# A change to a kernel

A Trainium2 kernel in raw Bass. Each change is traced through the code before it is run; then its result is given, and at the end why.

## The inputs

From the reference program:

~~~python
D_MODEL = 1024
BATCH = 1
SEQ = 1024
DEPTH = 2
GRID_W = 64
CTX_LEN = 256
ROPE_BASE = 10000.0
A_HEADS = 4
A_DQK = D_MODEL // (8 * A_HEADS)
A_DV = 2 * A_DQK
A_WIDTH = A_HEADS * A_DV
A_QK = A_HEADS * 2 * A_DQK
Q_BLOCK = 128
B_HEADS = 4
B_DK = D_MODEL // (4 * B_HEADS)
B_DV = D_MODEL // (4 * B_HEADS)
B_WIDTH = B_HEADS * B_DV
B_QK = B_HEADS * B_DK
RET_CHUNK = 128
RET_LOG_GAMMA = tuple(math.log(1.0 - 2.0 ** (-5 - h)) for h in range(B_HEADS))
C_GROUPS = 4
C_WIDTH = D_MODEL // 4
C_GW = C_WIDTH // C_GROUPS
POOL_WINDOWS = (2, 4, 8, 16)
D_WIDTH = D_MODEL // 4
CONV_K = 31
MIX_WIDTH = A_WIDTH + B_WIDTH + C_WIDTH + D_WIDTH
D_FF = ((8 * D_MODEL + 3 * 256 - 1) // (3 * 256)) * 256
COL_SIZES = (A_QK, A_WIDTH, B_QK, B_WIDTH, A_QK, B_QK, B_WIDTH, B_WIDTH, C_WIDTH, 2 * D_WIDTH)
CTX_COLS = A_QK + A_WIDTH + B_QK + B_WIDTH
IN_COLS = sum(COL_SIZES)
kernel_name = 'hybrid_diffusion_parallel_groups'
_drawn_inputs = setup_inputs
def setup_inputs(seed: int = 0) -> dict:
    key = jax.random.key(seed)
    ks = jax.random.split(key, 28)
    L, D = DEPTH, D_MODEL
    def nrm(k, shape, s):
        return jax.random.normal(k, shape, jnp.float32) * s
    def gain(k, shape):
        return 1.0 + 0.1 * jax.random.normal(k, shape, jnp.float32)
    return {
        'x': nrm(ks[0], (BATCH, SEQ, D), 1.0),
        'c': nrm(ks[1], (BATCH, D), 1.0),
        'ctx': nrm(ks[2], (BATCH, CTX_LEN, D), 1.0),
        'c_ctx': nrm(ks[3], (D,), 1.0),
        'w_ada': nrm(ks[4], (L, D, 6 * D), 0.5 * D ** -0.5),
        'b_ada': nrm(ks[5], (L, 6 * D), 0.02),
        'g_pre_mix': gain(ks[6], (L, D)),
        'g_post_mix': gain(ks[7], (L, D)),
        'g_pre_ffn': gain(ks[8], (L, D)),
        'g_post_ffn': gain(ks[9], (L, D)),
        'w_in': nrm(ks[10], (L, D, IN_COLS), D ** -0.5),
        'w_out': nrm(ks[11], (L, MIX_WIDTH, D), MIX_WIDTH ** -0.5),
        'lam_q1': nrm(ks[12], (L, A_DQK), 0.1),
        'lam_k1': nrm(ks[13], (L, A_DQK), 0.1),
        'lam_q2': nrm(ks[14], (L, A_DQK), 0.1),
        'lam_k2': nrm(ks[15], (L, A_DQK), 0.1),
        'g_subln': gain(ks[16], (L, A_DV)),
        'w_pool': nrm(ks[17], (L, C_GROUPS, C_GW, C_GW), C_GW ** -0.5),
        's_pool': 0.5 + 0.1 * jax.random.normal(ks[18], (L, C_WIDTH), jnp.float32),
        'conv_w': nrm(ks[19], (L, CONV_K, 1, D_WIDTH), CONV_K ** -0.5),
        'conv_b': nrm(ks[20], (L, D_WIDTH), 0.02),
        'conv_ln_g': gain(ks[21], (L, D_WIDTH)),
        'conv_ln_b': nrm(ks[22], (L, D_WIDTH), 0.02),
        'w_conv_out': nrm(ks[23], (L, D_WIDTH, D_WIDTH), D_WIDTH ** -0.5),
        'w_ffn_gate': nrm(ks[24], (L, D, D_FF), D ** -0.5),
        'w_ffn_up': nrm(ks[25], (L, D, D_FF), D ** -0.5),
        'w_ffn_down': nrm(ks[26], (L, D_FF, D), D_FF ** -0.5),
    }
def setup_inputs(seed=0):
    import zlib
    import numpy as np
    out = dict(_drawn_inputs(seed))
    spreads = {}
    factors = {'lam_q1': 26.857,
     'lam_k1': 5.361,
     'lam_q2': 8.0,
     'lam_k2': 200.0,
     'conv_b': 8.0,
     'conv_ln_g': 2.724,
     'conv_ln_b': 35.899,
     'g_subln': 3.816,
     's_pool': 3.522}
    for name, (base, spread) in spreads.items():
        noise = np.random.default_rng([zlib.crc32(name.encode()), seed]).standard_normal(out[name].shape)
        drawn = base * np.exp(spread * noise) if base else spread * noise
        out[name] = jnp.asarray(drawn.astype(out[name].dtype))
    for name, factor in factors.items():
        out[name] = (out[name] * factor).astype(out[name].dtype)
    return out
~~~

## The kernel

This version passes the check below. Parts that the changes do not touch are left out, as marked.

~~~python
import math
from contextlib import ExitStack
import numpy as np
import concourse.bass as bass
from concourse import mybir
ALU = mybir.AluOpType
ACT = mybir.ActivationFunctionType
AX = mybir.AxisListType
F32 = mybir.dt.float32
F16 = mybir.dt.float16
P = 128
D = 1024
# ... lines 13 to 15 left out
TOK = CTX + LAT
NTILE = TOK // P
CT = CTX // P
DFF = 2816
NF = DFF // P
FPARTS = (8, 6, 8)
NIN = 22
HA, DQ, DV = 4, 32, 64
HB, DK = 4, 64
TAPS, HALF = 31, 15
PADW = HALF + CTX + HALF + LAT + HALF
# ... lines 27 to 29 left out
H, U, G, Y = 0, 8, 16, 24
# ... lines 31 to 50 left out
        last = l == LAYERS - 1
        for first in (1, 3):
# ... lines 53 to 79 left out
def build(nc, a, out):
    with ExitStack() as ctx:
        def sb(name, shape, dt=F32):
            return ctx.enter_context(nc.sbuf_tensor(name, shape, dt))
        def sem(name):
            return ctx.enter_context(nc.semaphore(name))
        R = sb("R", [P, 32, TOK])
        X = sb("X", [P, 4 * PADW])
        stage = sb("stage", [P, 2, KD, P])
        whi = sb("whi", [P, 2, KD, P], F16)
        wlo = sb("wlo", [P, 2, KD, P], F16)
        ident = sb("ident", [P, P])
        ones = sb("ones", [P, P])
        perm = sb("perm", [P, P])
        SW = sb("SW", [P, 768])
        T = sb("T", [P, 1024])
        small = sb("small", [P, LAYERS, SM_W])
        vec = sb("vec", [P, LAYERS, 3, 2, 2, KD])
# ... lines 98 to 104 stand in the diff
        epsv = tiny[:, 1:3]
        smax = tiny[:, 4:8].rearrange("p (b c) -> p b c", b=2)
        nbias = tiny[:, 8:12].rearrange("p (b c) -> p b c", b=2)
        den = tiny[:, 12:16].rearrange("p (b c) -> p b c", b=2)
        beta = tiny[:, 24:26]
        st8 = sb("st8", [P, 4, 8])
        rl, rinv = st8[:, 3, 0:4], st8[:, 3, 4:8]
        PS = ctx.enter_context(nc.psum_tensor("PS", [P, 8, 512], F32))
        R16 = R[:, :, :].rearrange("p r t -> p (r t)").bitcast(F16).rearrange("p (r t) -> p r t", r=32)
# ... lines 114 to 116 left out
        def hlr(row, n, part, c0, w):
            return R16[:, row:row + n, bass.ds(part * TOK + c0, w)]
# ... lines 119 to 125 left out
        def half_row(row, part, c0, c1, l):
            a0, a1 = next(h for h in halves(l) if h[0] <= c0 < h[1])
            at = 2 * a0 + part * (a1 - a0) - a0
            return R16[:, row, at + c0:at + c1]
# ... lines 130 to 132 left out
        def vv(l, kind, norm, stream, d):
            return vec[:, l, kind, norm, stream, d:d + 1]
        def xrow(i):
            return X[:, i * PADW:i * PADW + TOK]
# ... lines 137 to 143 stand in the diff
        Kst = R16[:, G:G + 4, :].rearrange("p r t -> p (r t)").rearrange("p (h t) -> p h t", h=8)
        Qst = R16[:, G + 4:G + 8, :].rearrange("p r t -> p (r t)").rearrange("p (h t) -> p h t", h=8)
        RB = R[:, 18:20, :].rearrange("p r t -> p (r t)")
        dmask = RB[:, 0:1024].rearrange("p (d h c) -> p d h c", d=2, h=HB)
# ... lines 148 to 150 left out
        states = X[:, 2 * PADW:2 * PADW + 2 * NTILE * P].rearrange("p (d t c) -> p d t c", d=2, c=P)
        Sf, Sb = states[:, 0], states[:, 1]
        vw_fwd = SW[:, 0:512]
        KV_BANKS = ((7, 4), (5, 2))
# ... lines 155 to 163 stand in the diff
        PER_LAYER = dict(
            cd_tab=64, pads_zero=1, glu=2, conv=TAPS * 4, pooled=2, pool_ps=6, pool_hi=6, pool_done=6,
            mean_ps=1, centered=2, cd_sq=2, var_ps=1, ln_root=1, zed=2, zed_tanh=2, silu=2, pw_ps=6, pw_hi=6, pw_done=6,
            b_tab=32, gate_tanh=4, roped_ps=12, roped=12, d_tab=16,
            states_zero=1, tr_ps=NTILE, v_tok=NTILE, k_tok=NTILE, vw=NTILE, kv_ps=NTILE, state=NTILE - 1, kv_fwd=NTILE - 1,
            state_fwd=NTILE - 1,
# ... lines 170 to 176 stand in the diff
        S |= {n: sem(n) for n in PER_LAYER}
        ada_landed = [sem(f"ada_landed{i}") for i in range(KD)]
        w_landed = [sem(f"w_landed{j}") for j in range(2)]
        ffn_ring_landed = [sem(f"ffn_ring_landed{j}") for j in range(2)]
# ... lines 181 to 187 stand in the diff
        VALUE_BANKS = (1, 4, 2, 5)
        def arow(i):
            return (R[:, Y + i, :], xrow(i - 2), R[:, U + i - 4, :])[i // 2]
        def arow16(i, c0, c1):
            return R16[:, Y + i, c0:c1] if i < 2 else X16[:, 2 * PADW * (i - 2) + c0:2 * PADW * (i - 2) + c1]
        def rope_chunks(l):
            return [(row, c0, c1) for row in (G, G + 1, G + 4, G + 5) for c0, c1 in spans(0 if row < G + 4 else first_tok(l))]
        def rope_turn(l, i):
            return list(enumerate(rope_chunks(l)))[2 * i:2 * i + 2]
# ... lines 197 to 200 left out
        def at(name, l):
            return PER_LAYER[name] * l
# ... lines 203 to 256 left out
        def key_groups(nk):
            return [(g, min(4, nk - g)) for g in range(0, nk, 4)]
        def turned(p, w):
            return PS[:, 6, 0:w] if p < 2 else PSF[:, 1536 + TOK:1536 + TOK + w]
        def WTb(h, p):
            return wtb[3] if p == 0 and h % 2 else wtb[p]
        def back(r, h, n):
            return (r, h - n) if h >= n else (r - 1, HA + h - n)
        ADA_FIRST = 2 * KD
        SUM_AT = 9
# ... lines 267 to 275 stand in the diff
        ADA_F0 = ada0(1) - ADA_FFN
        ffn_ring = [T[:, :], X[:, 0:1024]]
        def pairs(eng, n, body, start=0):
            for i in range(2 * start):
# ... lines 280 to 287 left out
        def _(sp):
# ... lines 289 to 300 left out
            def modulation(i, j):
                sp.wait_ge(S["ada_used"], i + (ADA_F0 - 1))
                sp.dma_start(ffn_ring[j].rearrange("p (k m) -> p k m", k=KD),
                             a["w_ada"][bass.ds(i + ADA_F0, 1)].rearrange("a p k m -> p (a k) m")
                             ).then_inc(ffn_ring_landed[j], 16)
# ... lines 306 to 320 left out
            for l in range(LAYERS):
# ... lines 322 to 327 left out
                for j in range(2):
                    sp.dma_start(R[:, Y + j, :], a["cnt"][j]).then_inc(S["cd_tab"], 16)
                sp.dma_start(SW[:, :], a["swb"][l]).then_inc(S["cd_tab"], 16)
# ... lines 331 to 336 left out
                sp.wait_ge(S["tr_ps"], at("tr_ps", l) + NTILE)
                sp.dma_start(RB[:, 0:1024], a["dmask"]).then_inc(S["d_tab"], 16)
                sp.wait_ge(S["yb_done"], at("yb_done", l) + NTILE - first_tok(l) // P)
                for j in range(2):
                    sp.dma_start(xrow(2 + j), a["ropeA"][j]).then_inc(S["a_tab"], 16)
                sp.dma_start(SW[:, 0:704], a["stk"]).then_inc(S["a_tab"], 16)
# ... lines 343 to 386 left out
        def _(pe):
            mm = nc.tensor.matmul
            def gemm_unit(u, j, K, row0, t0, rows_from=None, t1=TOK, half_of=None):
# ... lines 390 to 392 left out
                def products(k, c0, c1):
                    for q, (w, part) in enumerate(((whi, 0), (whi, 1), (wlo, 0))):
                        row = hl(row0 + k, part, c0, c1) if half_of is None else half_row(row0 + k, part, c0, c1, half_of)
# ... lines 396 to 408 left out
            def gemm(u0, n, K, row0, t0, then=lambda i, j, r: None, rows_from=None, t1=TOK, half_of=None):
                def body(i, j, r):
                    first = isinstance(i, int) and i == 0
# ... lines 412 to 439 left out
            def ffn_modulation(i, j, turn):
                pe.wait_ge(ffn_ring_landed[j], 16 * turn + 16)
                for k in range(KD):
                    last = mm(PSF[:, bass.ds(2 * i + 3072, 2)], ffn_ring[j][:, k * P:(k + 1) * P], csil[:, k, :],
                              start=(k == 0), stop=(k == KD - 1))
                last.then_inc(S["ada_used"], 1)
            def attend(l, run, t_first, nt, nk):
                s = lambda n: S[f"{n}_{run}{l}"]
                groups = key_groups(nk)
                NG, keys = len(groups), nk * P
                def scores(r, h, c):
                    n = 4 * r + h
# ... lines 452 to 458 stand in the diff
                                  Kst[:, 2 * h + c, k0:k1], start=True, stop=True)
                    last.then_inc(s("scores"), 1)
                def turn(r, h, p):
                    n = 4 * r + h
                    k0, m = groups[p]
                    if p == 0:
                        pe.wait_ge(s("w"), n + 1)
# ... lines 466 to 472 stand in the diff
                                                   Wt[h % 2][:, (k0 + i) * P:(k0 + i + 1) * P], ident[:, :])
                    last.then_inc(s("wt_ps"), 1)
# ... lines 475 to 493 stand in the diff
                            last = mm(PSF[:, bass.ds(2 * ADA_PER[l] * r + (ADA_COL + 2 * i), 2)],
                                      ring[j][:, k * P:(k + 1) * P], csil[:, k, :], start=(k == 0), stop=(k == KD - 1))
# ... lines 496 to 504 stand in the diff
                def tile(r, first=False, last=False):
                    for h in range(HA):
                        two = h >= 2 or not first
# ... lines 508 to 526 stand in the diff
                    with pe.Fori(1, nt - 1) as r:
                        tile(r)
                tile(nt - 1, last=True)
                for h in (HA - 2, HA - 1):
                    if h == HA - 1:
# ... lines 532 to 539 stand in the diff
            for i in range(ADA_FIRST):
                if i == SUM_AT:
                    per_token(0)
                    spread(0)
                pe.wait_ge(ada_landed[i % KD], 16 * (i // KD + 1))
                for k in range(KD):
                    last = mm(PSF[:, 3072 + 2 * i:3074 + 2 * i], R[:, G + i, k * P:(k + 1) * P],
                              csil[:, k, :], start=(k == 0), stop=(k == KD - 1))
                last.then_inc(S["ada_used"], 1)
            for l in range(LAYERS):
# ... lines 550 to 557 left out
                for i in range(6):
                    gemm_unit(u0 + 10 + i, i % 2, KD, U, t0)
                    for m, (row, c0, c1) in rope_turn(l, i):
                        pe.wait_ge(S["slot_free"], u0 + (8 if row < G + 4 else 12))
# ... lines 562 to 627 left out
                def inner_scores(t):
                    if t == tq:
                        pe.wait_ge(S["state"], at("state", l) + NTILE - 1)
                        pe.wait_ge(S["kv_fwd"], at("kv_fwd", l) + NTILE - 1)
# ... lines 632 to 673 left out
                pe.wait_ge(S["yb_sum"], at("yb_sum", l) + NTILE - tq)
# ... lines 675 to 696 left out
                for t in range(NTILE):
                    if t >= 4:
                        pe.wait_ge(S["vt_done"], at("vt_done", l) + t - 3)
# ... lines 700 to 702 left out
                    last.then_inc(S["vt_ps"], 1)
                for n in ("stk_act", "stk_dve"):
                    pe.wait_ge(S[n], at(n, l) + len(stacks(l)) // 2)
                pe.wait_ge(S["vt_done"], at("vt_done", l) + NTILE)
                for run, t_first, nt, nk in attend_runs(l):
                    attend(l, run, t_first, nt, nk)
                    pe.wait_ge(S[f"ot_done_{run}{l}"], nt)
# ... lines 710 to 716 left out
                for q, nf, h, a0, a1, done in ffn_passes(l):
# ... lines 718 to 727 left out
                    pe.wait_ge(S["ffn_lo"], at("ffn_lo", l) + done + nf)
# ... lines 729 to 745 left out
        def _(act):
            A = nc.scalar.activation
            own = Chain(act, S["act_own"])
            def hi_part(v, j, K):
# ... lines 750 to 752 left out
                A(whi[:, j, 0:K, :], stage[:, j, 0:K, :], ACT.Copy, scale=WS).then_inc(S["w_hi"], 1)
# ... lines 754 to 764 left out
            def spread_out(k):
                inst, a0, a1 = STEPS[k]
                act.wait_ge(S["spread"], k + 1)
                A(xrow(1)[:, a0:a1], PSF[:, spread_to(k):spread_to(k) + a1 - a0], ACT.Copy).then_inc(S["inv"], 1)
            def square_row(d):
                return xrow(2 + d % 2 if d else 0)
            def square_of_h(k, d):
# ... lines 772 to 777 left out
                A(square_row(d)[:, a0:a1], R[:, H + d, a0:a1], ACT.Square).then_inc(S["h_sq_ready"], 1)
            def modulated(k, d):
# ... lines 780 to 782 left out
                row = wrow(d)
# ... lines 784 to 800 left out
            def attend(l, run, t_first, nt, nk):
                s = lambda n: S[f"{n}_{run}{l}"]
                groups = key_groups(nk)
                NG, keys = len(groups), nk * P
                def exps(r, h, c):
                    n = 4 * r + h
                    act.wait_ge(s("nbias"), 2 * n + (c + 1))
                    if not (isinstance(r, int) and n < 2):
# ... lines 809 to 844 stand in the diff
            act.wait_ge(S["smalls"], 64)
            A(T[:, 768:784], csil[:, :, :].rearrange("p k s -> p (k s)"), ACT.Tanh, scale=0.5).then_inc(S["c_tanh"], 1)
            act.wait_ge(S["lam_dots"], 1)
            A(lamv[:, 4:8], lamv[:, 0:4], ACT.Exp).then_inc(S["lam_exp"], 1)
            act.wait_ge(S["h_in"], 16 * KD)
            for d in range(KD):
                if d >= 3:
                    act.wait_ge(S["h_sq_used"], d - 2)
                A(square_row(d), R[:, H + d, :], ACT.Square).then_inc(S["h_sq_ready"], 1)
# ... lines 854 to 859 left out
            for l in range(LAYERS):
# ... lines 861 to 888 left out
                for j in range(2):
                    act.wait_ge(S["centered"], at("centered", l) + j + 1)
                    A(xrow(j)[:, t0:], R[:, Y + 6 + j, t0:], ACT.Square).then_inc(S["cd_sq"], 1)
                act.wait_ge(S["var_ps"], at("var_ps", l) + 1)
                A(xrow(2)[:, t0:], slot(1, t0), ACT.Sqrt, scale=1.0 / 256, bias=epsv[:, 1:2]).then_inc(S["ln_root"], 1)
                pool_hi(2, 4)
                for j in range(2):
                    act.wait_ge(S["zed"], at("zed", l) + j + 1)
                    A(xrow(j)[:, t0:], R[:, Y + 6 + j, t0:], ACT.Tanh, scale=0.5).then_inc(S["zed_tanh"], 1)
# ... lines 898 to 913 left out
                for i in range(NTILE):
                    act.wait_ge(S["tr_ps"], at("tr_ps", l) + i + 1)
                    A(vtok[:, B_ORDER[i], :], PS[:, (6, 3)[i % 2], 0:256], ACT.Copy).then_inc(S["v_tok"], 1)
                    if i >= 2:
                        act.wait_ge(S["kv_ps"], at("kv_ps", l) + i - 1)
                    A(T[:, (i % 2) * 256:(i % 2) * 256 + 256], PS[:, (6, 3)[i % 2], 256:512], ACT.Copy).then_inc(S["k_tok"], 1)
# ... lines 920 to 923 left out
                act.wait_ge(S["kv_ps"], at("kv_ps", l) + NTILE)
# ... lines 925 to 929 left out
                for n in range(NTILE - tq):
# ... lines 931 to 935 left out
                    A(SW[:, 0:512], ysum[n % 2], ACT.Square).then_inc(S["y_sq"], 1)
                for n in (NTILE - tq - 2, NTILE - tq - 1):
                    gated_hi(n)
                for v in range(A_UNITS):
# ... lines 940 to 942 left out
                    if v < 4:
                        tr = 0 if v < 2 else t0
                        A(arow(v)[:, tr:TOK], slot(v % 2, tr), ACT.Copy, scale=UNS * XS).then_inc(S["slot_free"], 1)
                    elif v == 5:
                        for j in range(2):
                            A(arow(4 + j), slot(j), ACT.Copy, scale=UNS * XS).then_inc(S["slot_free"], 1)
                    for m, (i, c0, c1) in enumerate(rotary(l)):
                        if i == v - 1:
                            act.wait_ge(S["rot"], at("rot", l) + m + 1)
                            A(arow16(i, 2 * c0, c0 + c1), T[:, 512:512 + c1 - c0], ACT.Copy).then_inc(S["rot_hi"], 1)
                for n, (m, i, j, c0, c1) in enumerate(stacks(l)):
                    if n % 2 == 0:
                        act.wait_ge(S["stk_ps"], at("stk_ps", l) + n + 1)
                        A((Kst, Qst)[i // 2][:, 4 * (i % 2) + j, c0:c1], PS[:, STACK_BANKS[n % 4], 0:c1 - c0],
# ... lines 957 to 964 stand in the diff
                last_q = len(FPARTS) - 1
                k1, k3 = step_of(4 * l + 1, 0), step_of(4 * l + 3, 0)
                def y_square(inst, half, i, src, scale):
# ... lines 968 to 971 left out
                    A(square_row(i)[:, b0:b1], src, ACT.Square, scale=scale).then_inc(S["y_sq_ready"], 1)
                for half, (b0, b1) in enumerate(halves(l)):
                    for i in range(KD):
# ... lines 975 to 980 left out
                        A(R[:, U + i, b0:b1], slot(i % 2, b0, b1), ACT.Copy, scale=UNS).then_inc(S["slot_free"], 1)
                for q, nf, h, a0, a1, done in ffn_passes(l):
                    def ffn_evac(i, j, r):
                        if j == 0:
                            act.wait_ge(S["slot_free"], i + (unit0(l, "gu", q, h) - 1))
                            A(xrow(1)[:, a0:a1], slot(0, a0, a1), ACT.Tanh, scale=UNS * 0.5).then_inc(S["g_tanh"], 1)
                        else:
                            act.wait_ge(S["slot_free"], i + (unit0(l, "gu", q, h) + 1))
                            A(hlr(G + r, 1, 0, a0, a1 - a0) if isinstance(r, int) else
                              R16[:, bass.ds(G + r, 1), a0:a1], xrow(3)[:, a0:a1], ACT.Copy).then_inc(S["ffn_hi"], 1)
# ... lines 991 to 998 left out
                    def down_evac(i, j, r):
                        if q == 0:
                            A(R[:, bass.ds(Y + i, 1), t0:], slot(j, t0), ACT.Copy, scale=UNS).then_inc(S["slot_free"], 1)
# ... lines 1002 to 1023 left out
        def _(dve):
            TS, TT, STT = nc.vector.tensor_scalar, nc.vector.tensor_tensor, nc.vector.scalar_tensor_tensor
            RED = nc.vector.tensor_reduce
            own = Chain(dve, S["dve_own"])
            def lo_part(v, j, K):
                dve.wait_ge(S["w_hi"], v + 1)
                STT(wlo[:, j, 0:K, :], stage[:, j, 0:K, :], WS, whi[:, j, 0:K, :],
                    ALU.mult, ALU.subtract).then_inc(S["w_lo"], 1)
# ... lines 1032 to 1041 left out
            def inverse_root(k):
# ... lines 1043 to 1045 left out
                TS(per_tok[:, 0, 0:n], PS[:, 7, 0:n], 1.0 / D, 1e-6, ALU.mult, ALU.add).then_inc(S["mean_sq"], 1)
# ... lines 1047 to 1061 left out
            def low_row(k, d):
# ... lines 1063 to 1067 left out
                TT(lo, wrow(d)[:, a0:a1], hi, ALU.subtract).then_inc(S["u_done"], 1)
# ... lines 1069 to 1103 left out
            def attend(l, run, t_first, nt, nk):
                s = lambda n: S[f"{n}_{run}{l}"]
                groups = key_groups(nk)
                NG, keys = len(groups), nk * P
                def maxima(r, h, c):
                    n = 4 * r + h
                    dve.wait_ge(s("scores"), 2 * n + (c + 1))
                    own.link(RED(smax[:, h % 2, c:c + 1], slot(c)[:, 0:keys], AX.X, ALU.max))
                    if not (isinstance(r, int) and n < 2):
# ... lines 1113 to 1123 stand in the diff
                    d1, d2 = den[:, h % 2, 0:1], den[:, h % 2, 1:2]
                    TS(rl[:, h:h + 1], d1, XS, None, ALU.mult)
                    own.link(nc.vector.reciprocal(beta[:, 1:2], d2))
                    own.link(STT(beta[:, 0:1], d1, lamv[:, 10 + l:11 + l], beta[:, 1:2], ALU.mult, ALU.mult))
                    if not (isinstance(r, int) and n < 2):
                        dve.wait_ge(s("wt_ps"), NG * n - NG)
                    STT(Wt[h % 2][:, 0:keys], P2[h % 2][:, 0:keys], beta[:, 0:1], P1[h % 2][:, 0:keys],
                        ALU.mult, ALU.add).then_inc(s("w"), 1)
# ... lines 1132 to 1139 stand in the diff
                    own.link(RED(st8[:, 0, 0:4], AO[:, 1, :, :], AX.X, ALU.add))
                    TS(st8[:, 1, 0:4], st8[:, 0, 0:4], 1.0 / DV, 1e-5, ALU.mult, ALU.add).then_inc(s("o_var"), 1)
                def out_norm(r):
                    dve.wait_ge(s("o_pow"), r + 1)
                    if not (isinstance(r, int) and r == 0):
                        dve.wait_ge(s("ot_ps"), r)
                    TT(AO[:, 2, :, :], AO[:, 0, :, :], st8[:, 2, 0:4].rearrange("p (h e) -> p h e", e=1).to_broadcast([P, HA, DV]),
# ... lines 1147 to 1182 stand in the diff
            def modulation(group, first, n, col):
                dve.wait_ge(S["ada_used"], first + n)
                dve.wait_ge(S["b_ada"], 16 * group + 16)
                mod = T[:, 384:384 + 2 * n]
                own.link(TT(mod.rearrange("p (m s) -> p m s", s=2), PSF[:, col:col + 2 * n].rearrange("p (m s) -> p m s", s=2),
                            bada[:, 0:n].rearrange("p (m s) -> p m s", s=1).to_broadcast([P, n, 2]), ALU.add))
                for b in range(n // KD):
                    l, m = divmod(first // KD + b, 6)
                    norm, kind = divmod(m, 3)
                    src = mod[:, 2 * KD * b:2 * KD * (b + 1)].rearrange("p (d s) -> p s d", s=2)
                    gain = sm(l, "g_post" if kind == 2 else "g_pre", KD * norm, KD).rearrange(
                        "p (s d) -> p s d", s=1).to_broadcast([P, 2, KD])
                    if kind == 0:
                        last = TS(vec[:, l, 1, norm], src, XS, None, ALU.mult)
                    elif kind == 1:
                        own.link(STT(vec[:, l, 0, norm], src, 1.0, gain, ALU.add, ALU.mult))
                        last = TS(vec[:, l, 0, norm], vec[:, l, 0, norm], XS, None, ALU.mult)
                    else:
                        last = TT(vec[:, l, 2, norm], src, gain, ALU.mult)
                last.then_inc(S["vec_ready"], 1)
# ... lines 1203 to 1205 left out
            RED(lamv[:, 0:4], T[:, 256:384].rearrange("p (m e) -> p m e", m=4), AX.X, ALU.add).then_inc(S["lam_dots"], 1)
# ... lines 1207 to 1214 left out
            own.link(TT(lamv[:, 8:10], e2[:, :, 0], e2[:, :, 1], ALU.subtract))
            own.link(TT(lamv[:, 14:16], s2[:, :, 0], s2[:, :, 1], ALU.max))
            for l in range(LAYERS):
                own.link(TS(lamv[:, 10 + l:11 + l], lamv[:, 8 + l:9 + l], -1.0, -LAM_INIT[l], ALU.mult, ALU.add))
                own.link(TS(sm(l, "g_sub"), sm(l, "g_sub"), XS * (1.0 - LAM_INIT[l]), None, ALU.mult))
                own.link(TS(sm(l, "s_pool", 0, 2), sm(l, "s_pool", 0, 2), XS, None, ALU.mult))
# ... lines 1221 to 1226 stand in the diff
            for l in range(LAYERS):
                t0 = first_tok(l)
                sp0 = spans(t0)
                u0 = unit0(l, "in")
                NS = len(segs(l))
                def gated_input(j):
                    dve.wait_ge(S["slot_free"], u0 + (2, 6)[j])
                    for p0, c0, n in segs(l):
                        last = STT(Xpad[:, j, p0:p0 + n], Gpad[:, j, p0:p0 + n], 1.0, Xpad[:, j, p0:p0 + n],
# ... lines 1236 to 1239 left out
                def tap(j, n):
                    for x, (p0, c0, w) in enumerate(segs(l)):
# ... lines 1242 to 1244 left out
                        if isinstance(n, int) and n == 0:
                            TS(acc, src, wv, sm(l, "conv_b", j), ALU.mult, ALU.add).then_inc(S["conv"], 1)
                        else:
                            dve.wait_ge(S["conv"], at("conv", l) + j * TAPS * NS + NS * n + (x + 1 - NS))
                            STT(acc, src, wv, acc, ALU.mult, ALU.add).then_inc(S["conv"], 1)
# ... lines 1250 to 1264 left out
                for i in range(6):
# ... lines 1266 to 1269 left out
                    else:
                        dve.wait_ge(S["gate_tanh"], at("gate_tanh", l) + i - 1)
                        STT(R[:, G + 4 + i, t0:], R[:, G + 4 + i, t0:], 1.0, slot(i % 2, t0),
                            ALU.add, ALU.mult).then_inc(S["slot_free"], 1)
                    for m, (row, c0, c1) in rope_turn(l, i):
# ... lines 1275 to 1277 left out
                        TT(R[:, row, c0:c1], R[:, row, c0:c1], T[:, 0:c1 - c0], ALU.add).then_inc(S["roped"], 1)
                        dve.wait_ge(S["roped"], at("roped", l) + m + 1)
                def pool_out(n0, n1):
                    for n in range(n0, n1):
                        j, (c0, c1) = n // len(sp0), sp0[n % len(sp0)]
                        dve.wait_ge(S["pool_hi"], at("pool_hi", l) + n + 1)
                        STT(hl(Y + 4 + j, 1, c0, c1), PS[:, 6 + n % 2, 0:c1 - c0], sm(l, "s_pool", j),
                            hl(Y + 4 + j, 0, c0, c1), ALU.mult, ALU.subtract).then_inc(S["pool_done"], 1)
                dve.wait_ge(S["mean_ps"], at("mean_ps", l) + 1)
                for j in range(2):
                    acc = R[:, Y + 6 + j, t0:]
                    STT(acc, slot(0, t0), -1.0 / 256, acc, ALU.mult, ALU.add).then_inc(S["centered"], 1)
# ... lines 1290 to 1293 left out
                for j in range(2):
                    acc = R[:, Y + 6 + j, t0:]
                    own.link(TT(acc, acc, xrow(2)[:, t0:], ALU.mult))
                    TS(acc, acc, sm(l, "ln_g", j), sm(l, "ln_b", j), ALU.mult, ALU.add).then_inc(S["zed"], 1)
                pool_out(2, 4)
                for j in range(2):
                    dve.wait_ge(S["zed_tanh"], at("zed_tanh", l) + j + 1)
                    STT(xrow(j)[:, t0:], xrow(j)[:, t0:], 1.0, R[:, Y + 6 + j, t0:],
                        ALU.add, ALU.mult).then_inc(S["silu"], 1)
                pool_out(4, 2 * len(sp0))
                for e in range(2):
                    for c, (c0, c1) in enumerate(sp0):
                        n = e * len(sp0) + c
                        dve.wait_ge(S["pw_hi"], at("pw_hi", l) + n + 1)
                        STT(hl(Y + 6 + e, 1, c0, c1), PS[:, n, 0:c1 - c0], XS * 0.5,
                            hl(Y + 6 + e, 0, c0, c1), ALU.mult, ALU.subtract).then_inc(S["pw_done"], 1)
# ... lines 1310 to 1312 left out
                def weighted(i):
# ... lines 1314 to 1319 left out
                    TT(heads(vw_fwd[:, c:c + 256]), heads(vtok[:, t, :]), by_head(8, 0), ALU.mult).then_inc(S["vw"], 1)
# ... lines 1321 to 1357 left out
                def centre(n):
# ... lines 1359 to 1368 left out
                    TT(y8(n), y8(n), b8(st8[:, 1, :]), ALU.subtract).then_inc(S["y_mid"], 1)
                def variance(n):
                    dve.wait_ge(S["y_sq"], at("y_sq", l) + n + 1)
                    own.link(RED(st8[:, 2, :], s8, AX.X, ALU.add))
                    TS(st8[:, 3, :], st8[:, 2, :], 1.0 / 64, 1e-6, ALU.mult, ALU.add).then_inc(S["y_var"], 1)
# ... lines 1374 to 1376 left out
                def gated(n):
# ... lines 1378 to 1381 left out
                    TT(gates[:, 0:2, :], gates[:, 0:2, :], gates[:, 2:4, :], ALU.add).then_inc(S["yb_sum"], 1)
                def gated_lo(n):
                    t = n + tq
                    dve.wait_ge(S["yb_hi"], at("yb_hi", l) + n + 1)
                    STT(hlr(Y + 2, 2, 1, t * P, P), R[:, G + 6:G + 8, t * P:(t + 1) * P], XS * 0.5 * UNS,
                        hlr(Y + 2, 2, 0, t * P, P), ALU.mult, ALU.subtract).then_inc(S["yb_done"], 1)
                dve.wait_ge(S["kv_fwd"], at("kv_fwd", l) + NTILE - 1)
                dve.wait_ge(S["kv_ps"], at("kv_ps", l) + NTILE)
# ... lines 1390 to 1408 left out
                for v in range(A_UNITS):
                    lo_part(u0 + 16 + v + 1, (v + 1) % 2, KD)
                    for m, (i, c0, c1) in enumerate(rotary(l)):
                        if i != v - 1:
                            continue
                        w, row = c1 - c0, arow(i)
                        dve.wait_ge(S["perm_ps"], at("perm_ps", l) + m + 1)
                        TT(T[:, 0:w], PS[:, 6 + m % 2, 0:w], xrow(3)[:, c0:c1], ALU.mult)
                        own.link(TT(row[:, c0:c1], row[:, c0:c1], xrow(2)[:, c0:c1], ALU.mult))
                        if m:
                            dve.wait_ge(S["rot_lo"], at("rot_lo", l) + m)
                        TT(T[:, 512:512 + w], row[:, c0:c1], T[:, 0:w], ALU.add).then_inc(S["rot"], 1)
                        dve.wait_ge(S["rot_hi"], at("rot_hi", l) + m + 1)
                        TT(arow16(i, c0 + c1, 2 * c1), T[:, 512:512 + w], arow16(i, 2 * c0, c0 + c1),
                           ALU.subtract).then_inc(S["rot_lo"], 1)
                for n, (m, i, j, c0, c1) in enumerate(stacks(l)):
                    if n % 2:
# ... lines 1426 to 1435 stand in the diff
                dve.wait_ge(S["vec_ready"], 2 * l + 2)
                (x0, x1), (y0, y1) = halves(l)
                last_q = len(FPARTS) - 1
                k1, k3 = step_of(4 * l + 1, 0), step_of(4 * l + 3, 0)
# ... lines 1440 to 1445 left out
                for q, nf, h, a0, a1, done in ffn_passes(l):
                    def ffn_evac(i, j, r):
                        if j == 0:
                            dve.wait_ge(S["g_tanh"], at("g_tanh", l) + r + (done + 1))
                            STT(xrow(2)[:, a0:a1], xrow(1)[:, a0:a1], 1.0, slot(0, a0, a1), ALU.add, ALU.mult).then_inc(S["slot_free"], 1)
                        else:
                            dve.wait_ge(S["units"], i + (unit0(l, "gu", q, h) + 1))
                            dve.wait_ge(S["slot_free"], i + unit0(l, "gu", q, h))
                            STT(xrow(3)[:, a0:a1], xrow(2)[:, a0:a1], 2.0 ** -17, slot(1, a0, a1), ALU.mult, ALU.mult).then_inc(S["slot_free"], 1)
                            dve.wait_ge(S["ffn_hi"], at("ffn_hi", l) + r + (done + 1))
                            TT(R16[:, bass.ds(G + r, 1), TOK + a0:TOK + a1], xrow(3)[:, a0:a1].rearrange("p (a t) -> p a t", a=1),
                               R16[:, bass.ds(G + r, 1), a0:a1], ALU.subtract).then_inc(S["ffn_lo"], 1)
# ... lines 1458 to 1464 left out
                    def down_evac(i, j, r):
                        if q:
                            dve.wait_ge(S["units"], i + (unit0(l, "down", q) + 1))
                            row = R[:, bass.ds(Y + i, 1), t0:]
                            STT(row, slot(j, t0).rearrange("p (a t) -> p a t", a=1), UNS, row,
                                ALU.mult, ALU.add).then_inc(S["slot_free"], 1)
# ... lines 1471 to 1477 left out
                    for half, (b0, b1) in enumerate(halves(l)):
                        for i in range(KD):
# ... lines 1480 to 1485 left out
                            row = R[:, Y + i, b0:b1]
                            STT(row, slot(i % 2, b0, b1), UNS, row, ALU.mult, ALU.add).then_inc(S["slot_free"], 1)
# ... lines 1488 to 1494 left out
        def _(pool):
            TT = nc.gpsimd.tensor_tensor
            own = Chain(pool, S["pool_own"])
            def add_square(k, d):
# ... lines 1499 to 1506 left out
                TT(xrow(0)[:, a0:a1], xrow(0)[:, a0:a1], xrow(2 + d % 2)[:, a0:a1], ALU.add).then_inc(S[used], 1)
# ... lines 1508 to 1590 left out
def _tables():
    f = np.float32
    tok = np.arange(LAT)
    row, col = (tok // 64).astype(f), (tok % 64).astype(f)
# ... lines 1595 to 1629 left out
        for n, c0 in ((CTX, 0), (LAT, CTX)):
# ... lines 1631 to 1684 left out
~~~

## The check

Each version is built for the chip and then run in the instruction-level simulator with its race detector on. The run must end, and the outputs must be finite and agree with the reference within bounds. A version can fail by a data race, a semaphore race, a deadlock, NaN or inf, wrong values, a read of memory that it has not written, or a refusal by the build. The simulator fills memory that was never written with NaN and refuses most reads of bytes that still belong to an earlier tile.

## Change 1, to the kernel above

~~~diff
--- before.py
+++ after.py
@@ -98,7 +98,7 @@
         csil = sb("csil", [P, KD, 2])
         bada = sb("bada", [P, 48])
         per_tok = sb("per_tok", [P, 2, NTILE])
-        tiny = sb("tiny", [P, 44])
+        tiny = sb("tiny", [P, 44 + DV])
         lamv = tiny[:, 8:24]
         rtab = tiny[:, 26:44]
         nhalf = tiny[:, 0:1]
@@ -137,7 +137,6 @@
         Xpad = X[:, :].rearrange("p (r t) -> p r t", r=4)
         Gpad = R[:, G:G + 7, :].rearrange("p r t -> p (r t)")[:, 0:6 * PADW].rearrange("p (r t) -> p r t", r=6)
         vtok = X[:, 0:NTILE * 256].rearrange("p (t c) -> p t c", c=256)
-        Vst = X[:, 0:NTILE * 256].bitcast(F16).rearrange("p (t h x e) -> p t h x e", t=NTILE, h=HA, x=2)
         wpw = SW[:, 0:512].rearrange("p (k e) -> p k e", k=2)
         wpool = SW[:, 512:768].rearrange("p (k e) -> p k e", k=2)
         stk = SW[:, :].bitcast(F16)[:, 0:4 * 352].rearrange("p (j c) -> p j c", j=4)
@@ -155,9 +154,11 @@
         P1 = [R[:, U + i, :] for i in range(2)]
         P2 = [R[:, U + 2 + i, :] for i in range(2)]
         Wt = [R[:, U + 4 + i, :] for i in range(2)]
-        wtb = [R16[:, row, c0:c0 + 2 * w].rearrange("p (x c) -> p x c", x=2)
-               for row, c0, w in ((U + 6, 0, 512), (U + 6, 1024, 512), (U + 6, 2048, 256), (U + 7, 1536, 512))]
+        wtb = [R[:, row, c0:c0 + w] for row, c0, w in ((U + 6, 0, 512), (U + 6, 512, 512), (U + 6, 1024, 256), (U + 7, 768, 512))]
         AO = R[:, U + 7, 0:768].rearrange("p (i h e) -> p i h e", i=3, h=HA)
+        halfsum = tiny[:, 44:44 + DV]
+        pv_head, o_cols = PS[:, 7, 0:P], PS[:, 7, 256:512]
+        headT = SW[:, 0:512].rearrange("p (h c) -> p h c", h=HA)
         cross = rtab[:, 0:8]
         wend = rtab[:, 8:16]
         g128 = rtab[:, 16:18]
@@ -170,7 +171,7 @@
             sc_ps=NTILE, masked=NTILE, y_ps=NTILE, y_mid=NTILE, y_sq=NTILE, y_var=NTILE, y_pow=NTILE, y_norm=NTILE,
             yt_ps=NTILE, yb_sum=NTILE, yb_hi=NTILE, yb_done=NTILE,
             a_tab=64, perm_ps=12, rot=12, rot_hi=12, rot_lo=12, stk_ps=48, stk_act=24, stk_dve=24,
-            vt_ps=NTILE, vt_hi=NTILE, vt_done=NTILE, g_tanh=NF + FPARTS[0], ffn_hi=NF + FPARTS[0], ffn_lo=NF + FPARTS[0])
+            vt_ps=NTILE, vt_done=NTILE, g_tanh=NF + FPARTS[0], ffn_hi=NF + FPARTS[0], ffn_lo=NF + FPARTS[0])
         S = {n: sem(n) for n in
              ("consts smalls b_ada csil c_tanh lam_dots lam_exp ada_used vec_ready small_const w_hi w_lo units "
               "slot_free act_own dve_own pool_own h_in out_done y_sq_ready y_sq_used h_sq_ready h_sq_used sumsq mean_sq root diag spread inv u_scaled u_hi u_done h_rows").split()}
@@ -181,7 +182,7 @@
         ring_landed = [sem(f"ring_landed{j}") for j in range(3)]
         for l in range(LAYERS):
             for run in (("c", "l") if l < LAYERS - 1 else ("l",)):
-                for n in "scores nbias exps w wt_ps wt_hi wt_lo pv o_sum o_var o_pow o_norm ot_ps ot_hi ot_done".split():
+                for n in "scores nbias exps w wt_ps wt pv pv_out o_ps o_sum o_var o_pow o_norm ot_ps ot_hi ot_done".split():
                     S[f"{n}_{run}{l}"] = sem(f"{n}_{run}_{l}")
         X16 = X[:, :].bitcast(F16)
         STACK_BANKS = (6, 7, 0, 3)
@@ -267,9 +268,8 @@
         ADA_PER = (3, 4)
         ADA_FFN = 3 * KD
         ADA_SLOTS = (3, 2)
-        ADA_COL = 7 * 512 + HA * DV
-        ADA_STEPS = ({(0, 0): (0,), (1, 0): (1,), (3, 0): (2,)},
-                     {(0, 0): (0,), (1, 0): (1,), (2, 1): (2,), (3, 0): (3,)})
+        ADA_COL = 7 * 512 + P
+        ADA_STEPS = ({0: (0,), 1: (1,), 3: (2,)}, {0: (0,), 1: (1,), 2: (2,), 3: (3,)})
         ring = [X[:, 2560:3584], X[:, 3584:4608], T[:, :]]
         def ada0(l):
             return ADA_FIRST + l * (ADA_PER[0] * (LAT // P) + ADA_FFN)
@@ -452,7 +452,7 @@
                     if not (isinstance(r, int) and n == 0):
                         pe.wait_ge(s("exps"), 2 * n + (c - 1))
                     if c and NG == 3 and not (isinstance(r, int) and n < 2):
-                        pe.wait_ge(s("wt_lo"), NG * n - NG)
+                        pe.wait_ge(s("wt"), NG * n - NG)
                     for k0 in range(0, keys, 512):
                         k1 = min(k0 + 512, keys)
                         last = mm(slot(c)[:, k0:k1], Qst[:, 2 * h + c, bass.ds((t_first + r) * P, P)],
@@ -466,7 +466,7 @@
                     if p == 2:
                         pe.wait_ge(s("exps"), 2 * n + 4 if not (isinstance(r, int) and n == 4 * nt - 1) else 2 * n + 2)
                     elif not (isinstance(r, int) and n == 0 and p == 0):
-                        pe.wait_ge(s("wt_lo"), NG * n + p)
+                        pe.wait_ge(s("wt"), NG * n + p)
                     o = turned(p, m * P)
                     for i in range(m):
                         last = nc.tensor.transpose(o[:, i * P:(i + 1) * P],
@@ -475,19 +475,21 @@
                 def values(r, h, p):
                     n = 4 * r + h
                     k0, m = groups[p]
-                    pe.wait_ge(s("wt_lo"), NG * n + (p + 1))
-                    if p == 0 and h == 0 and not (isinstance(r, int) and r == 0):
-                        pe.wait_ge(s("o_sum"), r)
+                    pe.wait_ge(s("wt"), NG * n + (p + 1))
                     for i in range(m):
-                        for q, (x, v) in enumerate(((0, 0), (0, 1), (1, 0))):
-                            last = mm(PS[:, 7, h * DV:(h + 1) * DV], WTb(h, p)[:, x, i * P:(i + 1) * P],
-                                      Vst[:, k0 + i, h, v, :],
-                                      start=(k0 + i == 0 and q == 0), stop=(p == NG - 1 and i == m - 1 and q == 2))
+                        k, b = k0 + i, DV * ((k0 + i) % 2)
+                        last = mm(pv_head[b:b + DV, :], vtok[:, k, h * DV:(h + 1) * DV],
+                                  WTb(h, p)[:, i * P:(i + 1) * P], start=(k < 2), stop=(k >= nk - 2))
                     last.then_inc(s("pv"), 1)
-                def modulation(r, h, place):
+                def token_major(r):
+                    pe.wait_ge(s("pv_out"), 4 * r + HA)
+                    for h in range(HA):
+                        last = mm(o_cols[:, h * DV:(h + 1) * DV], headT[:, h, :], halfsum, start=True, stop=True)
+                    last.then_inc(s("o_ps"), 1)
+                def modulation(r, h):
                     if run != "l":
                         return
-                    for i in ADA_STEPS[l].get((h, place), ()):
+                    for i in ADA_STEPS[l].get(h, ()):
                         j = i % ADA_SLOTS[l]
                         pe.wait_ge(ring_landed[j], 16 * (l + 1) * r + (LAT // P * 16 * l + 16 * (i // ADA_SLOTS[l] + 1)))
                         for k in range(KD):
@@ -496,9 +498,8 @@
                         last.then_inc(S["ada_used"], 1)
                 def turn_out(r):
                     pe.wait_ge(s("o_norm"), r + 1)
-                    pe.wait_ge(s("wt_lo"), NG * (4 * r + 5) if not (isinstance(r, int) and r == nt - 1) else NG * 4 * nt)
                     for j in range(2):
-                        last = nc.tensor.transpose(PS[:, 6, j * P:(j + 1) * P],
+                        last = nc.tensor.transpose(o_cols[:, j * P:(j + 1) * P],
                                                    AO[:, 2, :, :].rearrange("p h e -> p (h e)")[:, j * P:(j + 1) * P],
                                                    ident[:, :])
                     last.then_inc(s("ot_ps"), 1)
@@ -508,19 +509,25 @@
                         if two:
                             for p in range(1, NG):
                                 turn(*back(r, h, 2), p)
-                        modulation(r, h, 0)
                         scores(r, h, 1)
                         if h == 2 and not first:
+                            token_major(r - 1)
+                        if h == 3 and not first:
                             turn_out(r - 1)
-                            pe.wait_ge(s("ot_done"), r)
                         if h or not first:
                             turn(*back(r, h, 1), 0)
                         if h < HA - 1 or not last:
                             scores(*((r, h + 1) if h < HA - 1 else (r + 1, 0)), 0)
+                        if h > 2 or not first:
+                            pe.wait_ge(s("pv_out"), 4 * r + (h - 2))
+                        if h == 2 and not first:
+                            pe.wait_ge(s("o_sum"), r)
+                        if h == 3 and not first:
+                            pe.wait_ge(s("ot_done"), r)
+                        modulation(r, h)
                         if two:
                             for p in range(NG):
                                 values(*back(r, h, 2), p)
-                        modulation(r, h, 1)
                 scores(0, 0, 0)
                 tile(0, first=True)
                 if nt > 2:
@@ -532,8 +539,10 @@
                         turn(nt - 1, h, 0)
                     for p in range(1, NG):
                         turn(nt - 1, h, p)
+                    pe.wait_ge(s("pv_out"), 4 * nt - HA + h)
                     for p in range(NG):
                         values(nt - 1, h, p)
+                token_major(nt - 1)
                 turn_out(nt - 1)
             pe.wait_ge(S["smalls"], 64)
             pe.wait_ge(S["csil"], 1)
@@ -809,36 +818,46 @@
                         act.wait_ge(s("w"), n - 1)
                     A((P1, P2)[c][h % 2][:, 0:keys], slot(c)[:, 0:keys], ACT.Exp, scale=SCORE,
                       bias=nbias[:, h % 2, c:c + 1], accum_out=den[:, h % 2, c:c + 1]).then_inc(s("exps"), 1)
-                def wt_hi(r, h, p):
+                def wt_copy(r, h, p):
                     n = 4 * r + h
                     w = groups[p][1] * P
                     act.wait_ge(s("wt_ps"), NG * n + (p + 1))
                     if p or not (isinstance(r, int) and n < 2):
                         if not (isinstance(r, int) and n == 0):
                             act.wait_ge(s("pv"), NG * n + (p + 1 - (NG if p else 2 * NG)))
-                    A(WTb(h, p)[:, 0, 0:w], turned(p, w), ACT.Copy).then_inc(s("wt_hi"), 1)
+                    A(WTb(h, p)[:, 0:w], turned(p, w), ACT.Copy).then_inc(s("wt"), 1)
+                def pv_copy(r, h):
+                    act.wait_ge(s("pv"), NG * (4 * r + h + 1))
+                    if not (isinstance(r, int) and r == 0):
+                        act.wait_ge(s("o_ps"), r)
+                    A(headT[:, h, :], pv_head, ACT.Copy).then_inc(s("pv_out"), 1)
                 def out_hi(r):
                     act.wait_ge(s("ot_ps"), r + 1)
-                    A(hlr(Y, 2, 0, (t_first + r) * P, P), PS[:, 6, 0:256].rearrange("p (j t) -> p j t", j=2),
+                    A(hlr(Y, 2, 0, (t_first + r) * P, P), o_cols.rearrange("p (j t) -> p j t", j=2),
                       ACT.Copy, scale=sm(l, "g_sub")).then_inc(s("ot_hi"), 1)
                 def tile(r, first=False):
                     for h in range(HA):
+                        if h == 3 or not first:
+                            pv_copy(*back(r, h, 3))
                         if h >= 2 or not first:
                             for p in range(1, NG):
-                                wt_hi(*back(r, h, 2), p)
+                                wt_copy(*back(r, h, 2), p)
                         exps(r, h, 0)
-                        if h == 2 and not first:
+                        if h == 3 and not first:
                             out_hi(r - 1)
                         if h or not first:
-                            wt_hi(*back(r, h, 1), 0)
+                            wt_copy(*back(r, h, 1), 0)
                         exps(r, h, 1)
                 tile(0, first=True)
                 with act.Fori(1, nt) as r:
                     tile(r)
+                pv_copy(nt - 1, 1)
                 for p in range(1, NG):
-                    wt_hi(nt - 1, HA - 2, p)
+                    wt_copy(nt - 1, HA - 2, p)
+                pv_copy(nt - 1, 2)
                 for p in range(NG):
-                    wt_hi(nt - 1, HA - 1, p)
+                    wt_copy(nt - 1, HA - 1, p)
+                pv_copy(nt - 1, 3)
                 out_hi(nt - 1)
             for d in range(KD):
                 act.dma_start(R[:, H + d, :], a["x"][d]).then_inc(S["h_in"], 16)
@@ -957,8 +976,7 @@
                           ACT.Copy).then_inc(S["stk_act"], 1)
                 for t in range(NTILE):
                     act.wait_ge(S["vt_ps"], at("vt_ps", l) + t + 1)
-                    A(Vst[:, t, :, 0, :], PS[:, VALUE_BANKS[t % 4], 0:256].rearrange("p (h e) -> p h e", h=HA),
-                      ACT.Copy).then_inc(S["vt_hi"], 1)
+                    A(vtok[:, t, :], PS[:, VALUE_BANKS[t % 4], 0:256], ACT.Copy).then_inc(S["vt_done"], 1)
                 for run, t_first, nt, nk in attend_runs(l):
                     attend(l, run, t_first, nt, nk)
                 (x0, x1), (y0, y1) = halves(l)
@@ -1113,11 +1131,6 @@
                         dve.wait_ge(s("exps"), 2 * n + (c - 3))
                     TS(nbias[:, h % 2, c:c + 1], smax[:, h % 2, c:c + 1], -SCORE, lamv[:, 12 + l:13 + l] if c == 0 else None,
                        ALU.mult, ALU.add if c == 0 else ALU.bypass).then_inc(s("nbias"), 1)
-                def wt_lo(r, h, p):
-                    n = 4 * r + h
-                    w = groups[p][1] * P
-                    dve.wait_ge(s("wt_hi"), NG * n + (p + 1))
-                    TT(WTb(h, p)[:, 1, 0:w], turned(p, w), WTb(h, p)[:, 0, 0:w], ALU.subtract).then_inc(s("wt_lo"), 1)
                 def combine(r, h):
                     n = 4 * r + h
                     dve.wait_ge(s("exps"), 2 * n + 2)
@@ -1132,8 +1145,8 @@
                     if h == HA - 1:
                         own.link(nc.vector.reciprocal(rinv[:, :], rl[:, :]))
                 def out_sum(r):
-                    dve.wait_ge(s("pv"), NG * (4 * r + 4))
-                    TT(AO[:, 0, :, :], PS[:, 7, 0:256].rearrange("p (h e) -> p h e", h=HA),
+                    dve.wait_ge(s("o_ps"), r + 1)
+                    TT(AO[:, 0, :, :], o_cols.rearrange("p (h e) -> p h e", h=HA),
                        rinv[:, :].rearrange("p (h e) -> p h e", e=1).to_broadcast([P, HA, DV]), ALU.mult).then_inc(s("o_sum"), 1)
                     dve.wait_ge(s("o_sum"), r + 1)
                     own.link(TT(AO[:, 1, :, :], AO[:, 0, :, :], AO[:, 0, :, :], ALU.mult))
@@ -1147,36 +1160,27 @@
                        ALU.mult).then_inc(s("o_norm"), 1)
                 def out_lo(r):
                     dve.wait_ge(s("ot_hi"), r + 1)
-                    STT(hlr(Y, 2, 1, (t_first + r) * P, P), PS[:, 6, 0:256].rearrange("p (j t) -> p j t", j=2),
+                    STT(hlr(Y, 2, 1, (t_first + r) * P, P), o_cols.rearrange("p (j t) -> p j t", j=2),
                         sm(l, "g_sub"), hlr(Y, 2, 0, (t_first + r) * P, P), ALU.mult, ALU.subtract).then_inc(s("ot_done"), 1)
                 def tile(r, first=False):
                     for h in range(HA):
                         maxima(r, h, 0)
-                        if h >= 2 or not first:
-                            for p in range(1, NG):
-                                wt_lo(*back(r, h, 2), p)
-                        if h == 2 and not first:
+                        if h == 3 and not first:
                             out_norm(r - 1)
                         if h or not first:
                             combine(*back(r, h, 1))
                         if h == 2 and not first:
+                            out_sum(r - 1)
+                        if h == 3 and not first:
                             out_lo(r - 1)
                         maxima(r, h, 1)
-                        if h or not first:
-                            wt_lo(*back(r, h, 1), 0)
-                        if h == 1 and not first:
-                            out_sum(r - 1)
                 per = 8 + 8 + 1 + 2
                 tile(0, first=True)
                 with dve.Fori(1, nt) as r:
                     own.enter(r - 1, per)
                     tile(r)
                 own.leave(nt - 1, per)
-                for p in range(1, NG):
-                    wt_lo(nt - 1, HA - 2, p)
                 combine(nt - 1, HA - 1)
-                for p in range(NG):
-                    wt_lo(nt - 1, HA - 1, p)
                 out_sum(nt - 1)
                 out_norm(nt - 1)
                 out_lo(nt - 1)
@@ -1221,6 +1225,7 @@
             own.link(TS(lamv[:, 12:14], lamv[:, 14:16], 0.0, -1.0, ALU.max, ALU.mult))
             lo_part(0, 0, UK[0])
             dve.wait_ge(S["consts"], 32)
+            TT(halfsum, ident[:, 0:DV], ident[:, DV:P], ALU.add)
             inverse_root(0)
             modulation(0, 0, ADA_FIRST, 3072)
             scale_rows(0)
@@ -1426,10 +1431,6 @@
                         dve.wait_ge(S["stk_ps"], at("stk_ps", l) + n + 1)
                         nc.vector.tensor_copy((Kst, Qst)[i // 2][:, 4 * (i % 2) + j, c0:c1],
                                               PS[:, STACK_BANKS[n % 4], 0:c1 - c0]).then_inc(S["stk_dve"], 1)
-                for t in range(NTILE):
-                    dve.wait_ge(S["vt_hi"], at("vt_hi", l) + t + 1)
-                    TT(Vst[:, t, :, 1, :], PS[:, VALUE_BANKS[t % 4], 0:256].rearrange("p (h e) -> p h e", h=HA),
-                       Vst[:, t, :, 0, :], ALU.subtract).then_inc(S["vt_done"], 1)
                 for run, t_first, nt, nk in attend_runs(l):
                     attend(l, run, t_first, nt, nk)
                 modulation(2 * l + 1, ada0(l), ADA_PER[l] * (LAT // P), ADA_COL)
~~~

### Trace

1. The hunks, in order.
   - `tiny` grows by 64 fp32, and `Vst` goes, leaving fp32 `vtok`.
   - `wtb` becomes fp32. New views are `halfsum` (tiny 44:108), `pv_head` (bank 7, columns 0:128), `o_cols` (bank 7, 256:512) and `headT` (SW 0:512).
   - Semaphores `vt_hi`, `wt_hi`, `wt_lo` go; `wt`, `pv_out`, `o_ps` come.
   - `ADA_COL` moves to bank 7 column 128, with `ADA_STEPS` keyed by head.
   - PE: `scores` and `turn` wait on `wt`; `values` is transposed; `token_major` is new; `turn_out` moves from bank 6 to bank 7; the order in `tile` and the epilogue changes.
   - ACT: `wt_copy`, `pv_copy`, `out_hi` from bank 7, and one value copy.
   - DVE: low parts removed, `out_sum`, `out_norm` and `out_lo` moved, `halfsum` computed.

2. Arithmetic. `values` has lhsT `vtok[:, k, h*DV:(h+1)*DV]` [128,64] and rhs [128,128], so it writes [64,128] at partitions 0 or 64 by parity of k. `start=(k < 2)` clears quadrants 0-1, then 2-3. With nk=10 the stops are k=8 and 9; with nk=2 each half starts and stops at once. `halfsum[p, e]` is 1 where p mod 64 = e, so `headT[:, h, :]` against it gives [128 queries, 64], the sum of both halves. Operands are fp32 and outputs lie in one bank. The values are right.

3. Is `halfsum` written before its first read? `TT(halfsum, ident...)` follows `consts` 32. The PE reads it only after many later DVE increments on the same FIFO. Both inputs start at partition 0. Closed.

4. Buffers. `wtb` byte ranges in U+6 are 0:2048, 2048:4096 and 4096:5120, and in U+7 3072:5120; AO ends at 3072. No overlap. `headT` covers the `stk` table, whose matmuls end before `stk_act`/`stk_dve`, awaited by the PE before attention; `pv_copy` follows `pv`. Rewriting waits for `o_ps` ≥ r, the end of `token_major(r-1)`. The next layer's SW load has its waits in omitted lines; no verdict rests on them. The 256 extra bytes per partition are small, but `small`'s width is omitted, so the total cannot be formed.

5. Does `rinv` survive the later `out_sum(r-1)`? In tile r it now follows `combine(r,0)` and `combine(r,1)`, which rewrite `rl[0:2]`. `rinv` is recomputed only at h=3, in `combine(r-1,3)` run at tile r's h=0, and next at tile r+1. Closed. DVE links stay 8+8+1+2 per trip.

6. Banks 5 and 6. `turn` p=0 waits `wt` ≥ NG*n and p=1 waits NG*n+1, so ACT has finished with bank 6. For p=2 in bank 5, `exps` ≥ 2n+4 frees slot 1, and the next score into it waits `wt` ≥ NG*n-NG. `wt_copy` waits `pv` before reusing its SBUF buffer. Closed.

7. Deadlock, middle tile. At h=2 the PE does `token_major(r-1)`, which needs `pv_out` 4r; ACT makes `pv_copy(r-1,3)` first in its h=2, after `values(r-1,3)` at PE h=1. `o_sum` ≥ r needs `o_ps`, already issued. At h=3 `ot_done` ≥ r needs `out_hi(r-1)`, after `exps(r,3,0)`; its scores were issued at PE h=2. `pv_copy(r,0)` needs `values(r,0)`, also at h=2. `combine(r,2)` needs turns of head (r,0), done. No cycle. In the epilogue `pv_out` 4nt-2 and 4nt-1 are reached by copies of heads 1 and 2.

8. Bank 7 is now written by the PE and read by ACT and DVE, in columns of one bank. The Trainium skill's PSUM page says a TensorE write and another engine's access collide in the same bank and quadrant even at disjoint columns. Each PE write after a read is checked.
   - `values` of head n: waits `pv_out` ≥ n, so the previous copy is over. Modulation follows the same wait.
   - `token_major(r-1)`: waits `pv_out` ≥ 4r, all four copies done.
   - Writes after it: `o_sum` ≥ r, the DVE read done.
   - Writes after `turn_out`: `ot_done` ≥ r, both reads done.
   - No accumulation group is split: a head's matmuls are contiguous, and modulation runs between heads.

9. The remaining one: `values(r,0)` ends PE h=2, then at h=3 `turn_out(r-1)` writes bank 7 while ACT's `pv_copy(r,0)` may read it. What orders them? `turn_out` now has only `pe.wait_ge(s("o_norm"), r + 1)`. For NG=3, the preceding `scores(r,3,1)` waits `wt` ≥ 3(4r+2). That includes `wt_copy(r,1,2)`, which ACT issues after `pv_copy(r,0)`; ACT is strict FIFO, so this run closes.

10. Run "c" in layer 0: `attend_runs` is omitted, yet `if c and NG == 3` and `key_groups` point to a run with another NG. CTX is 256, so nk=2 gives NG=1, nt=2. Tile r=1, h=3: `range(1, NG)` is empty, so no `turn`. `scores(1,3,1)` has n=7 and waits `exps` ≥ 14, that is `exps(1,2,1)`, the instruction just before `pv_copy(1,0)` on ACT. The `wt` wait is skipped.

11. Does `o_norm` ≥ 1 imply the copy? DVE reaches `out_norm(0)` after `maxima(1,3,0)`: `scores` ≥ 15 (issued before `values(1,0)`), and for the bias `exps` ≥ 11. `o_pow` follows `o_var` from `out_sum(0)`. None needs `pv_out` 5. The PE waits for `pv_out` ≥ 4r+1 only after `turn_out`. So the PE transpose into columns 256:512 and the ACT read of 0:128, both on all 128 partitions, are unordered; both become ready close to the end of `exps(1,2,1)`.

12. Weighing: numbers, buffers and semaphore progress hold. The removed `wt_lo` wait left `turn_out` with no edge to `pv_copy(r,0)` when NG is 1. The likely first failure is a bank 7 conflict in the context run, PE write against ACT read. What stays uncertain is the omitted `attend_runs` and how bank accesses at disjoint columns are reported.

Verdict before the run: it fails with a data race (chance of passing: 36 in 100).

### Result

The version failed with a data race.

~~~text
PsumBankConflict: PSUM bank conflict (core 0): PE WRITE(PS) and the earlier Activation READ(PS) both use PSUM bank 7, partitions 0-31, and nothing orders them: the earlier instruction is Activation instruction #248 and engine PE is only synchronized with Activation instructions through #247.
Prior Instruction I-13286 : ACT Activation wait:S[o_ps_c_0]>=1 out=[dt.float32@SW_set:[[768, 128], [1, 128]]] in=[dt.float32@PS_set+3584:[[4096, 128], [1, 128]], 0, 1, 0] func=ActivationFunctionType.Copy  update:S[pv_out_c_0]++1
Current Instruction I-3655 :  PE Matmult wait:S[o_norm_c_0]>=1 out=[dt.float32@PS_set+3840:[[4096, 128], [1, 128]]] in=[dt.float32@ident_set:[[128, 128], [1, 128]], dt.float32@R_set+19712:[[40960, 128], [1, 128]]] start_tensor_calc=True stop_tensor_calc=True is_transpose=True tile_size=(128, 128) tile_position=(0, 0) 
~~~

## Trying a fix

Steps 10 and 11 found this: Activation #248, waiting `o_ps_c_0` >= 1, is `pv_copy(1, 0)`; the PE Matmult waiting `o_norm_c_0` >= 1 is `turn_out(0)`; PE knows Activation only through #247. The repair must put `pv_out` >= 4r + 1 before that transpose.

~~~diff
--- before.py
+++ after.py
@@ -514,4 +514,5 @@
                             token_major(r - 1)
                         if h == 3 and not first:
+                            pe.wait_ge(s("pv_out"), 4 * r + 1)
                             turn_out(r - 1)
                         if h or not first:
~~~

`pv_copy(r, 0)` raises `pv_out` to 4r + 1, so its read of bank 7 precedes the transposes. It needs only `values(r, 0)` and `o_ps` >= r, both issued at PE h=2, so no cycle arises. The next increment needs `values(r, 1)`, issued after the wait. The epilogue's `turn_out` is covered by `token_major`. Remaining risks are the omitted waits around SW and any initialisation of `tiny`; the other printed bank 7 accesses are ordered, so passing is likely. Chance of passing: 85 in 100.

The patched version passed the check.

The run confirms that the added wait closes the conflict; the patched version was not run on a chip. The patch cures the fault: `turn_out(r - 1)` can no longer overlap `pv_copy(r, 0)`, and where one key group is used the next `turn`, behind it on PE, now follows that copy too. Outside the last tile the next `scores` followed it already, through its `exps` wait. The later wait for 4r + 1 at h = 3 now repeats it, except in the first tile. No other printed place needs the same mend.

## Why change 1 failed

The deciding rule is the one on the Trainium skill's PSUM page: a TensorE write and a ScalarE read in one bank and quadrant collide even at disjoint columns, giving error 1004 and mostly wrong data for the reader. A run on a chip can go wrong whenever the two overlap. Before the change `turn_out` wrote bank 6, and ACT made no head copy out of bank 7 that it could meet.

The trace in hindsight. The forecast was right. Steps 9 to 11 decided it: they name the pair and the `exps` ≥ 14 edge that stops one instruction short.

Step 12's cause is false: "The removed `wt_lo` wait left `turn_out` with no edge". For `turn_out(r - 1)` that wait asked NG * (4r + 1), or 5 at r = 1 and NG = 1. Carried over to `wt`, 5 is reached by `wt_copy(1, 0, 0)` at ACT h = 1, before `pv_copy(1, 0)` at h = 3, so it would not have covered the read. The move from bank 6 to bank 7 made the edge necessary.

Step 10 rested on the omitted `attend_runs`; the semaphore names in the message settle that run `c` exists. Step 11's "close to the end" is a timing guess. The doubt about disjoint columns is settled: the checker refuses unordered accesses there too, and the patched version, which orders the pair, passes.

To carry over. When a write is moved into a PSUM bank and quadrant that another engine also reads or writes, at whatever columns, check that a wait, direct or through a chain, orders it against each such access for every loop shape, including the run where a conditional wait such as `NG == 3` drops out.
